# A transformer block with forget-gate attention, spatial gating and feed-forward layers

A Trainium2 kernel in Tile, and a series of changes to it. Each change is traced through the code, then its result is given.

The kernel multiplies fp32 matrices on TensorE as float32r high and low halves, keeping three of the four half products outside the attention, and gathers the results in eight PSUM banks with tags k0 to k7. Query, key and weight data come in by DMA on the SP queue; ScalarE makes most of the high halves and the exponentials, and VectorE and GpSimd make the low halves and the sums. The attention loop runs 96 steps and three more behind them: eight heads of twelve transposed groups each, with the gated branch's matmuls filling in between. Tile gives each tile a slot of its tag and sets every semaphore. `Pace.settle` models the traced instructions, chooses one order per engine, and adds it as edges that must agree with Tile's slots and banks.

## The inputs

The reference program's inputs, by name, type and shape:

~~~text
x: float32 [1, 1024, 1024]
norm_mix_g: float32 [1, 1024]
w_in: float32 [1, 1024, 2568]
b_forget: float32 [1, 8]
gmlp_norm_g: float32 [1, 512]
w_spatial: float32 [1, 8, 128, 128]
b_spatial: float32 [1, 8, 128]
w_out: float32 [1, 1024, 1024]
norm_ffn_g: float32 [1, 1024]
w_up: float32 [1, 1024, 5632]
conv_w: float32 [1, 3, 5632]
conv_b: float32 [1, 5632]
w_down: float32 [1, 2816, 1024]
norm_final_g: float32 [1024]
~~~

## The kernel

This version passes the check below. Parts that the changes do not touch are left out, as marked.

~~~python
from contextlib import ExitStack
import concourse.bass as bass
import concourse.tile as tile
from concourse import mybir
from concourse.masks import make_identity
from concourse._compat import with_exitstack
F32 = mybir.dt.float32
F32R = mybir.dt.float32r
BF16 = mybir.dt.bfloat16
AF = mybir.ActivationFunctionType
ALU = mybir.AluOpType
AX = mybir.AxisListType
P = 128
EPS = 1e-6
BIG = 3.0e38
NFF = 22
WARM = 11
GATE = ((2, 2, 2), (2, 2, 2), (2, 2, 2), (0, 0, 0))
BEHIND = 2
C_G1, C_BS, C_CW = 0, 8, 16
C_CB = C_CW + 44 * 3
C_N = C_CB + 44
SET = {"Exp": 1, "Sqrt": 2, "Gelu_apprx_tanh": 3, "Ln": 4, "Silu": 5}
HOP = 60
class Pace:
    def __init__(self, tc):
        self.tc, self.slot, self.ring, self.prev, self.held = tc, {}, {}, {}, {}
    def keep(self, t, key):
        name = t.tensor.name if hasattr(t, "tensor") else t.name
        self.slot[name] = key
        self.prev[name] = self.held.get(key)
        self.held[key] = name
    def pool(self, p):
        pace = self
        class Paced:
            def tile(self, shape, dt, tag=None, bufs=None, name=None, **kw):
                if tag is None:
                    t = p.tile(shape, dt, name=name, **kw)
                    pace.keep(t, (id(p), name))
                    return t
                n = pace.ring.get((id(p), tag), 0)
                pace.ring[id(p), tag] = n + 1
                b = bufs or 4
                tag = "%s.%d" % (tag, n % b) if b > 1 else tag
                t = p.tile(shape, dt, tag=tag, bufs=1, name=name, **kw)
                pace.keep(t, (id(p), tag))
                return t
            def release(self):
                p.release()
        return Paced()
    def start(self):
        self.first = len(self.tc.nc.cur_bb.bb.instructions)
    def view(self, a):
        ap = getattr(a, "bass_ap", None)
        t = getattr(ap, "tensor", None)
        if t is None:
            return None
        dims = [tuple(d) for d in a.ap]
        if t.name in self.slot:
            if self.slot[t.name][0] in self.banks:
                return t.name, 0, P, 1, True
            step = 1
            for s in t.shape[1:]:
                step *= s
            p0, off = divmod(ap.offset, step)
            n = dims[0][1] if dims[0][0] else 1
            mask, run = 1, 1
            starts = [off]
            rest = sorted((d for d in dims[1:] if d[0]), reverse=True)
            if rest and rest[-1][0] == 1:
                run = rest.pop()[1]
            for s, c in rest:
                starts = [o + s * k for o in starts for k in range(c)]
            mask = 0
            for o in starts:
                mask |= ((1 << run) - 1) << o
# ... lines 77 to 79 left out
    def cost(self, i, eng):
        def size(a):
            n = 1
            for s, c in list(a.ap)[1:]:
                n *= c
            return n
        ins = [a for a in i.ins if getattr(a, "bass_ap", None) is not None]
        outs = [a for a in i.outs if getattr(a, "bass_ap", None) is not None]
        sb = lambda a: a.bass_ap.tensor.name in self.slot and not self.psum(a)
        n = size(outs[0]) if outs else 1
        kind = type(i).__name__
        if "DMA" in kind:
            b = max(size(a) * list(a.ap)[0][1] * 4 for a in ins + outs)
            return 60 if eng == "SP" else 270, b / 330.0 + 1700, b / 330.0
        if eng == "PE":
            m = size(ins[0])
            w = size(ins[1])
            exact = "float32r" not in str(ins[0].dtype) and "float32" in str(ins[0].dtype) and not i.is_transpose
            c = 4 * max(m / 2.4, 25) + 230 if exact else max(m / 2.4 + 13.4, w / 1.2 + 2)
            return c, m / 2.4 + 176, 0
        ptr = sum(1 for a in ins if size(a) == 1 and n > 1)
        if eng == "DVE":
            if "Custom" in kind:
                return n / .96 + 212, n / .96 + 292, 0
            if "Reduce" in kind:
                return size(ins[0]) / .96 + 70, size(ins[0]) / .96 + 150, 0
            if "Reciprocal" in kind:
                return 150 + 6 * n, 150 + 6 * n, 0
            full = [a for a in ins if size(a) > 1 or n == 1]
            if "TensorTensor" not in kind and len(full) < 2 and not ptr:
                d = n / (1.92 if all(sb(a) for a in ins + outs) else .96) + 150
            else:
                d = n / .96 + 146 + (60 if ptr else 0)
            return d - 80, d, 1 if sum(1 for a in full if size(a) > 8 and sb(a)) >= 2 else 0
        if eng == "ACT":
            d = n / 1.2 + (160 if any(self.psum(a) for a in ins) else 195) + 100 * ptr
            return (d + 95, d + 190, 0) if len(outs) > 1 else (d - 100, d, 0)
        if "TensorTensor" in kind:
            return 2.0 * n + 160, 2.17 * n + 180, 1
        return .85 * n + 180, .85 * n + 180, 1
    def psum(self, a):
        return self.slot.get(a.bass_ap.tensor.name, (0, ""))[0] in self.banks
    banks = ()
    def settle(self, rounds=3):
        names = {mybir.EngineType.PE: "PE", mybir.EngineType.DVE: "DVE", mybir.EngineType.Activation: "ACT",
                 mybir.EngineType.Pool: "POOL", mybir.EngineType.SP: "SP"}
        ops, seen, uses, opens = [], {}, {}, {}
        for i in list(self.tc.nc.cur_bb.bb.instructions)[self.first:]:
            eng = names.get(i.engine)
            rd = [v for v in map(self.view, i.ins) if v]
            wr = [v for v in map(self.view, i.outs) if v]
            if eng is None or not wr:
                continue
            k = len(ops)
            if eng == "PE" and not i.start_tensor_calc:
                rd = rd + wr
            deps = set()
            for w, vs in ((False, rd), (True, wr)):
                for name, a, b, m, tile_ in vs:
                    old, keep, hits = seen.setdefault(name, []), [], 0
                    for o in old:
                        hit = o[2] < b and a < o[3] and o[4] & m
                        if hit and (w or o[1]):
                            deps.add(o[0])
                            hits += 1
                        if not (w and hit and a <= o[2] and o[3] <= b and not o[4] & ~m and tile_):
                            keep.append(o)
                    keep.append((k, w, a, b, m))
                    seen[name] = keep
                    if tile_:
                        uses.setdefault(name, set()).add(k)
                        if not hits:
                            opens.setdefault(name, set()).add(k)
            deps.discard(k)
            c = self.cost(i, eng)
            ops.append((i, eng, c, deps, SET.get(str(getattr(i, "func", "")).split(".")[-1], 0) if eng == "ACT" else 0))
        for name, ks in opens.items():
            old = self.prev[name]
            while old is not None and old not in uses:
                old = self.prev[old]
            for k in ks if old is not None else ():
                ops[k][3].update(uses[old] - {k})
        n = len(ops)
        succ = [[] for _ in range(n)]
        for k, o in enumerate(ops):
            for d in o[3]:
                succ[d].append(k)
        line, count = [k for k in range(n) if not ops[k][3]], [len(o[3]) for o in ops]
        for k in line:
            for q in succ[k]:
                count[q] -= 1
                if not count[q]:
                    line.append(q)
        assert len(line) == n, [(ops[k][0].name, str(ops[k][0])) for k in range(n) if count[k]][:4]
        at, t = [0.0] * n, 0.0
        for k, o in enumerate(ops):
            at[k] = t
            if o[1] == "PE":
                t += o[2][0]
        best = None
        for _ in range(rounds):
            due = [0.0] * n
            for k in reversed(line):
                o = ops[k]
                d = at[k] if o[1] == "PE" else at[k] + SLACK
                for s in succ[k]:
                    d = min(d, due[s] - o[2][1] - HOP)
                due[k] = d
            order, start, end = self.run(ops, succ, due)
            if best is None or end < best[0]:
                best = (end, order)
            at = start
        for eng, seq in best[1].items():
            for x, y in zip(seq, seq[1:]):
                self.tc.add_manual_dep(ops[y][0], ops[x][0].name, mybir.DependencyInfo(
                    mybir.DependencyClass.NoSync, mybir.DependencyReason.DATA), reason="order")
        return best[0]
    def run(self, ops, succ, due):
        n = len(ops)
        left = [len(o[3]) for o in ops]
        ready = [0.0] * n
        can = {e: [] for e in ("PE", "DVE", "ACT", "POOL", "SP")}
# ... lines 202 to 206 left out
        for k in range(n):
            if not left[k]:
                can[ops[k][1]].append(k)
        while done < n:
            pick = None
            for e, ks in can.items():
                if not ks:
                    continue
                f = free[e]
                soon = min(max(f, ready[k]) for k in ks)
                k = min((k for k in ks if ready[k] <= soon + LOOK[e]), key=lambda k: (due[k], k))
                s = max(f, ready[k])
                if pick is None or s < pick[0]:
                    pick = (s, k)
            s, k = pick
            i, e, (cad, lat, x), deps, fn = ops[k]
            can[e].remove(k)
            if fn and fn != table:
                s += 1283 if table else 0
                table = fn
            if e in port and x:
                s = max(s, port["POOL" if e == "DVE" else "DVE"])
                port[e] = s + cad
            dma = "DMA" in type(i).__name__
            free[e] = s + cad
            if dma:
                bus = max(s + 300, bus) + x
                fin = bus + 1500
            else:
                fin = s + lat
            start[k] = s
            end = max(end, fin)
            order[e].append(k)
            done += 1
            for q in succ[k]:
                r = s + cad if ops[q][1] == e and not dma else fin + HOP
                if r > ready[q]:
                    ready[q] = r
                left[q] -= 1
                if not left[q]:
                    can[ops[q][1]].append(q)
        return order, start, end
SLACK = 30000.0
LOOK = {"PE": 0.0, "DVE": 0.0, "ACT": 0.0, "POOL": 0.0, "SP": 0.0}
def after(tc, later, earlier):
    tc.add_manual_dep(later.ins, earlier.ins.name, mybir.DependencyInfo(
        mybir.DependencyClass.NoSync, mybir.DependencyReason.DATA), reason="order")
@with_exitstack
def block_kernel(ctx: ExitStack, tc: tile.TileContext, xT, xtok, wuv, wv, wqk, wf, cpk, bfv,
                 ggain, g2r, gfr, wsp, woa, wos, wup, wdn, out):
    nc = tc.nc
    act, dve, pool, pe, sp = nc.scalar, nc.vector, nc.gpsimd, nc.tensor, nc.sync
    pace = Pace(tc)
    cst = pace.pool(ctx.enter_context(tc.tile_pool(name="cst", bufs=1)))
    sml = pace.pool(ctx.enter_context(tc.tile_pool(name="sml", bufs=4)))
    early = pace.pool(tc.alloc_tile_pool(name="early", bufs=1))
    raws = pace.pool(tc.alloc_tile_pool(name="raws", bufs=1, side="right"))
    late = pace.pool(tc.alloc_tile_pool(name="late", bufs=1, side="right"))
    drm = ctx.enter_context(tc.tile_pool(name="drm", bufs=1, space=bass.MemoryType.DRAM))
    psa0 = ctx.enter_context(tc.tile_pool(name="psa", bufs=1, space=bass.MemoryType.PSUM))
    psa = pace.pool(psa0)
    pace.banks = (id(psa0),)
    pace.start()
    pn = {}
    def ring_bank(which, places):
        n = pn.get(which, 0)
        pn[which] = n + 1
        return psa.tile([P, 512], F32, tag="k%d" % places[n % len(places)], bufs=1, name=nm(which))
    uid = [0]
    def nm(s):
        uid[0] += 1
        return f"{s}_{uid[0]}"
    BUFS = {"x1": 2, "x2": 2, "t3": 1, "t2": 1, "t01": 1, "V": 4, "H0": 1, "H1": 1, "H2": 1, "H3": 1, "G0": 1, "G1": 1, "G2": 1, "G3": 1, "wy": 2, "gg": 2,
            "pt": 3, "A": 2, "whl": 4, "raw": 4}
    LATE = ("A", "G0", "G1", "G2", "G3", "whl", "pt")
    hn, gn = [0], [0]
    def sb(tag, shape, dt=F32):
        if tag == "H":
            tag = "H%d" % (hn[0] % 4)
            hn[0] += 1
        if tag == "G":
            tag = "G%d" % (gn[0] % 4)
            gn[0] += 1
        return (raws if tag == "raw" else late if tag in LATE else early).tile(shape, dt, tag=tag, bufs=BUFS[tag], name=nm(tag))
    def bank():
        return ring_bank("b", (0, 1, 2, 3))
    def sbank():
        return ring_bank("s", (4, 5, 6, 7))
    def f32(ap):
        return ap.bitcast(F32)
    cp = cst.tile([P, C_N], F32, name="cp")
# ... lines 298 to 300 left out
    eps = cst.tile([P, 1], F32, name="eps")
    one = cst.tile([P, 1], F32, name="one")
    lim = cst.tile([P, 1], F32, name="lim")
    dve.memset(eps, EPS)
    warm = sb("gg", [P, 512], BF16)
    dve.memset(warm, 0.0)
    act.activation(lim, eps, AF.Copy)
    wps = sbank()
    for _ in range(WARM):
        pe.matmul(wps, warm[:, 0:P], warm, start=True, stop=True)
    dve.memset(one, 1.0)
    dve.memset(lim, BIG)
    ident = cst.tile([P, P], F32, name="ident")
    make_identity(nc, ident)
    maskb = cst.tile([P, P], BF16, name="maskb")
    pool.memset(maskb, 0.0)
    pool.affine_select(out=maskb, in_=maskb, pattern=[[-1, P]], compare_op=ALU.is_ge,
                       fill=BIG, base=0, channel_multiplier=1)
    pad = cst.tile([P, 25], F32, name="pad")
    dve.memset(pad, 0.0)
    ng1 = cst.tile([P, 8], F32, name="ng1")
    dve.tensor_scalar(out=ng1, in0=g1, scalar1=-1.0, scalar2=None, op0=ALU.mult)
    rstd1 = cst.tile([P, 8], F32, name="rstd1")
    ss1 = cst.tile([P, 8], F32, name="ss1")
    qd = drm.tile([8, 2, 64, 1024], F32, name="qd")
    kd = drm.tile([8, 2, 64, 1024], F32, name="kd")
    rbd = drm.tile([8, P], F32, name="rbd")
    ncd = drm.tile([8, 1024], F32, name="ncd")
    vd = drm.tile([2, P, 2, 512], F32, name="vd")
    hpd = drm.tile([8, P, 1024], F32, name="hpd")
    h2d = drm.tile([8, P, 1024], F32, name="h2d")
    hx = drm.tile([NFF // 2, 7, P, 512], F32, name="hx")
    rsd = drm.tile([8, 8, P], F32, name="rsd")
    def split_w(src, hl, hi_eng="act", lo_eng="dve"):
        h, l = hl
# ... lines 336 to 343 left out
    gates = {}
    def behind(inst, key):
        if key in gates:
            after(tc, inst, gates[key])
    def xset(tags):
        return [sb(t, [P, 2, 2, 512], F32R) for t in tags]
    RAW = {n: [sb(t, [P, 2, 512]) for t in tags] for n, tags in (
        ("x21", ("V", "V")), ("x11", ("H", "H")), ("x22", ("x1", "x2")), ("x12", ("t3", "t2")))}
    XS = {n: xset(tags) for n, tags in (("B11", ("V", "V")), ("T2", ("H", "H")), ("B21", ("x1", "x2")))}
    def xs(n, hl, k):
        return XS[n][k // 2][:, hl, k % 2, :]
    def x2(n, hl, j):
        return XS[n][j][:, hl, :, :]
    def gk(k, neg=False):
        return (ng1 if neg else g1)[:, k:k + 1]
    def xr(n, k):
        return RAW[n][k // 2][:, k % 2, :]
    def load_x(n, k, row, hf):
        sp.dma_start(out=xr(n, k), in_=xT[row * P:(row + 1) * P, hf * 512:hf * 512 + 512])
    lo, hi = slice(0, 512), slice(512, 1024)
    RTAG = ("wy", "wy", "whl", "whl", "whl", "whl")
    rn = [0]
    def ring(dt=F32R):
        rn[0] += 1
        return sb(RTAG[(rn[0] - 1) % 6], [P, 2, 512], dt)
    def psq(tag):
        return bank() if tag in "ab" else sbank()
    def own(n, src, k, row):
        act.activation(xs(n, 0, k), src, AF.Copy, scale=gk(row))
        dve.scalar_tensor_tensor(out=xs(n, 1, k), in0=src, scalar=gk(row), in1=f32(xs(n, 0, k)),
                                 op0=ALU.mult, op1=ALU.subtract)
    def hl_of(n, j, src):
        act.copy(x2(n, 0, j), src)
        dve.tensor_tensor(out=x2(n, 1, j), in0=src, in1=f32(x2(n, 0, j)), op=ALU.subtract)
# ... lines 378 to 401 left out
    def tsplit(src, neg=False):
        w = ring()
        if neg:
            act.activation(w[:, 0], src, AF.Copy, scale=-1.0)
# ... lines 406 to 409 left out
        return w
    def tmul(banks, w, n, k, first, apart=False):
        ops = [(m, c) for m in range(4) for c in range(3)]
        for m, c in sorted(ops, key=lambda o: (o[1] > 0, o)) if apart else ops:
            ms = slice(m * P, (m + 1) * P)
            xi, wi = ((0, 0), (0, 1), (1, 0))[c]
            pe.matmul(banks[m], xs(n, xi, k)[:, ms], w[:, wi, :], start=(first and k == 0 and c == 0),
                      stop=(k == 3 and c == 2), skip_group_check=True)
    def tprod(banks, src, n, first, neg=False):
        for k in range(4):
            tmul(banks, tsplit(src(k), neg), n, k, first)
    def gelu(t, tt):
        act.activation(t, t, AF.Gelu_apprx_tanh, scale=rstd1[:, tt:tt + 1])
    B = [bank() for _ in range(4)]
    S = [sbank() for _ in range(4)]
# ... lines 425 to 434 left out
    def values_low(k):
        for i, n in ((0, "B11"), (1, "B21")):
            tmul(B, tsplit(wl[k // 2][:, k % 2, i, :]), n, k, i == 0)
# ... lines 438 to 455 left out
    def sum23(k):
        a11, a21, a22 = ua[k][:, 0, :], gb[k][:, 0, :], gb[k][:, 1, :]
        s2.append(sb("gg", [P, 512]))
        dve.tensor_tensor(out=a11, in0=a21, in1=a11, op=ALU.add)
        dve.tensor_tensor(out=s2[k], in0=a11, in1=a22, op=ALU.add)
    def sum4(k):
        a12 = ua[k][:, 1, :]
        dve.tensor_tensor(out=a12, in0=s2[k], in1=a12, op=ALU.add)
# ... lines 464 to 474 left out
    B, S = S, B
# ... lines 476 to 533 left out
    def product(ps, w, n, first):
        c = 0
        for k in range(4):
            ks = slice(k * P, (k + 1) * P)
            for wi, xi in ((0, 0), (0, 1), (1, 0)):
                pe.matmul(ps, w[:, wi, ks], xs(n, xi, k), start=(first and c == 0), stop=(c == 11),
                          skip_group_check=True)
                c += 1
    class Weights:
        def __init__(self, i):
            self.a, self.b = sb("raw", [P, 2, 512]), sb("raw", [P, 2, 512])
            sp.dma_start(out=self.a, in_=wqk[i, :, 2:4, :])
            sp.dma_start(out=self.b, in_=wqk[i, :, 0:2, :])
            self.w = {}
            self.src = {"A11": self.a[:, 0, :], "A12": self.a[:, 1, :], "A22": self.b[:, 1, :]}
        def split(self, *names):
            for n in names:
                self.w[n] = tsplit(self.src[n])
        def sums(self):
# ... lines 553 to 556 left out
            pool.tensor_tensor(out=a21, in0=a21, in1=a22, op=ALU.add)
            self.src.update({"S3": a11, "S2": s2_, "S1": a21})
        def last_sum(self):
            a12 = self.a[:, 1, :]
            pool.tensor_tensor(out=a12, in0=self.src["S2"], in1=a12, op=ALU.add)
            self.src["S4"] = a12
    W = [Weights(0)]
# ... lines 564 to 580 left out
    def forget():
# ... lines 582 to 601 left out
        for hf in range(2):
            ps = sbank()
            ops = ([("B11", k, k) for k in range(4)] + [("B21", k, 4 + k) for k in range(4)] if hf == 0 else
                   [("B22", k, 8 + k) for k in range(4)] + [("T3", k, 12 + k) for k in range(4)])
            for i, (n, k, wi) in enumerate(ops):
                for s in range(2):
                    pe.matmul(ps[0:64, :], w[:, wi, :], xs(n, s, k), start=(i == 0 and s == 0),
# ... lines 609 to 611 left out
    def forget_sums(c, r, zr):
# ... lines 613 to 620 left out
        dve.tensor_tensor(out=v3(z), in0=v3(z), in1=bfb.unsqueeze(2).to_broadcast((P, 8, 8)), op=ALU.add)
        dve.scalar_tensor_tensor(out=e, in0=z, scalar=-1.0, in1=z, op0=ALU.mult, op1=ALU.max)
        act.activation(e, e, AF.Exp, scale=-1.0)
        act.activation(e, e, AF.Ln, bias=one[:, 0:1])
        dve.tensor_scalar(out=z, in0=z, scalar1=-1.0, scalar2=0.0, op0=ALU.mult, op1=ALU.max)
        dve.tensor_tensor(out=z, in0=z, in1=e, op=ALU.add)
        dve.tensor_copy(lh, z)
# ... lines 628 to 640 left out
    gms = cst.tile([P, 64], F32, name="gms")
    gg = []
    def gate_work():
        for hf in (1, 0):
# ... lines 645 to 652 left out
            dve.reciprocal(r, r)
            if not gg:
                gg.append(sb("gg", [P, 512]))
                sp.dma_start(out=gg[0], in_=ggain.to_broadcast((P, 512)))
# ... lines 657 to 665 left out
    def gate(n):
        for _ in range(n):
            next(gw, None)
# ... lines 669 to 676 left out
            for j in range(2):
                sp.dma_start(out=dst[2 * i + j].rearrange("s d t -> d s t")[:, :, o], in_=t[j * 64:(j + 1) * 64, :, o])
    vgs = []
    def vg_split(c):
        vgs.append(sb("H", [P, 2, 2, 8, 64], F32R))
        for hf in (1, 0):
            src = vgt[hf][:, :, c * P:(c + 1) * P].rearrange("p t (g d) -> p g t d", g=2)
            h = vgs[c][:, 0, :, hf * 4:hf * 4 + 4, :]
            l = vgs[c][:, 1, :, hf * 4:hf * 4 + 4, :]
            act.copy(h, src)
            dve.tensor_tensor(out=l, in0=src, in1=f32(h), op=ALU.subtract)
    def head_loads(h):
        ab, nb = sb("x1", [P, 2, 1024], F32R), sb("x2", [P, 2, 1024], F32R)
        A, B, ck, B2 = ab[:, 0, :], ab[:, 1, :], f32(nb[:, 0, :]), nb[:, 1, :]
        sp.dma_start(out=f32(A), in_=qd[h].rearrange("s d t -> (s d) t"))
        sp.dma_start(out=f32(B), in_=kd[h].rearrange("s d t -> (s d) t"))
        sp.dma_start(out=f32(B2[0:64, :]), in_=kd[h, 1])
        sp.dma_start(out=f32(B2[64:128, :]), in_=kd[h, 0])
        sp.dma_start(out=ck, in_=ncd[h:h + 1, :].to_broadcast((P, 1024)))
        return A, B, ck, B2
    loaded, wvr = {}, []
    def wv_load():
        t = sb("raw", [P, 2, 512])
        sp.dma_start(out=t, in_=wv[len(wvr)])
        wvr.append(t)
    def nxt_of(i):
        if i == 3:
            wv_load()
            wv_load()
            while True:
                yield None
        w = Weights(i + 1)
        W.append(w)
# ... lines 710 to 717 left out
    def qk_step(i, qa, nxt):
# ... lines 719 to 745 left out
        dve.tensor_tensor(out=tk[:, 1, lo], in0=u2, in1=qc, op=ALU.subtract)
        emit(tk, kd, i, 1.0, (lo, hi))
        gate(GATE[i][1])
        qa = next(nxt)
# ... lines 750 to 768 left out
    RTAG = ("whl",) * 6
    w0 = [tsplit(wvr[k][:, 0, :], True) for k in range(4)]
    V = []
    def evac_v(tt, ps):
        if tt % 2 == 0:
            V.append(sb("V", [P, 2, 8, 2, 64], F32R))
        v = V[tt // 2]
        p3 = ps.rearrange("p (h d) -> p h d", h=8)
        act.activation(v[:, tt % 2, :, 0, :], p3, AF.Copy, scale=rstd1[:, tt:tt + 1])
        dve.scalar_tensor_tensor(out=v[:, tt % 2, :, 1, :], in0=p3, scalar=rstd1[:, tt:tt + 1],
                                 in1=f32(v[:, tt % 2, :, 0, :]), op0=ALU.mult, op1=ALU.subtract)
# ... lines 780 to 800 left out
    SGTAG = ("H2", "H3", "H0", "H1")
# ... lines 802 to 810 left out
    def turn_b(c, hf):
        o, ps = slice(hf * 512, hf * 512 + 512), tps[c, hf]
        dve.tensor_tensor(out=sgT[c][:, 1, o], in0=ps, in1=f32(sgT[c][:, 0, o]), op=ALU.subtract)
    vds = []
# ... lines 815 to 817 left out
    SP_ = [4 + (pn["s"] + m) % 4 for m in range(4)]
    S = [sbank() for _ in range(4)]
    def lbank():
        return ring_bank("lg", (0, 1, 2))
    def tbank():
        return ring_bank("tr", (3, SP_[2]))
    def obank():
        return ring_bank("po", (SP_[3],))
    def fbank():
        return ring_bank("fl", (SP_[0], SP_[1]))
    attT = [None] * 4
    attF = [None] * 4
    TTAG = [("gg", "gg"), ("wy", "wy"), ("G0", "G2"), ("G1", "G3")]
    PIECES = [(j, c) for j in range(8) for c in range(0, (j + 1) * P, 512)]
    GROUPS = [(0, k) for k in range(4)] + [(1, k) for k in range(8)]
    class Head:
        def __init__(self, h):
            self.h, self.p, self.hh = h, h // 2, h % 2
            self.A, self.B, self.ck, self.B2 = loaded.pop(h, None) or head_loads(h)
            self.rs = sml.tile([P, 8], F32, tag="rs", name=nm("rs"))
            self.pair, self.t, self.lg, self.pt, self.po, self.mn = {}, {}, {}, {}, {}, {}
# ... lines 839 to 847 left out
        def logits(self, j, c):
            n = (j + 1) * P
            e = min(n, c + 512)
            qs = slice(j * P, (j + 1) * P)
            ps = self.lg[j, c] = lbank()
            pe.matmul(ps[:, 0:e - c], self.A[:, qs], self.B[:, c:e], start=True, stop=False)
            pe.matmul(ps[:, 0:e - c], self.A[:, qs], self.B2[:, c:e], start=False, stop=True)
        def least(self, j, c):
            n, t, ps = (j + 1) * P, self.t[j], self.lg[j, c]
            e = min(n, c + 512)
            m = sml.tile([P, 1], F32, tag="mn%d" % (c // 512), name=nm("mn"))
# ... lines 859 to 862 left out
        def expo(self, j):
            act.activation(self.t[j], self.t[j], AF.Exp, bias=self.mn[j], scale=-1.0, accum_out=self.rs[:, j:j + 1])
        def turn(self, hf, k):
            o = max(0, k - 4 * hf) * P
            ps = tbank()
            for q in range(max(k, 4 * hf), 4 * hf + 4):
                pe.transpose(ps[:, (q - 4 * hf) * P:(q - 4 * hf + 1) * P], self.t[q][:, k * P:(k + 1) * P], ident)
            self.pt[hf, k] = (ps, o)
        def cast(self, hf, k):
            ps, o = self.pt[hf, k]
            pt = sb("pt", [P, 2, 512], F32R)
            act.copy(pt[:, 0, o:512], ps[:, o:512])
            self.pt[hf, k] = (ps, o, pt)
        def lows(self, hf, k):
            ps, o, pt = self.pt[hf, k]
            dve.tensor_tensor(out=pt[:, 1, o:512], in0=ps[:, o:512], in1=f32(pt[:, 0, o:512]), op=ALU.subtract)
        def weigh(self, hf, k):
            _, o, pt = self.pt[hf, k]
            if k == 0:
                self.po[hf] = obank()
            lhs = V[k // 2][:, k % 2, self.h, :, :].rearrange("p s d -> p (s d)")
            for s in range(2):
                pe.matmul(self.po[hf][:, o:512], lhs, pt[:, s, o:512], start=(k == 0 and s == 0),
                          stop=(k == 4 * hf + 3 and s == 1), skip_group_check=True)
        def leave_a(self, hf):
            o, r = slice(hf * 512, hf * 512 + 512), slice(self.hh * 64, self.hh * 64 + 64)
            act.copy(attF[self.p][r, 0, o], self.po[hf][64:128, :])
        def leave_d(self, hf):
            o, r = slice(hf * 512, hf * 512 + 512), slice(self.hh * 64, self.hh * 64 + 64)
            dve.tensor_tensor(out=attF[self.p][r, 0, o], in0=self.po[hf][0:64, :], in1=attF[self.p][r, 0, o], op=ALU.add)
        def sums_a(self):
            dve.reciprocal(self.rs, self.rs)
        def sums_b(self):
            self.ptr = tbank()
            pe.transpose(self.ptr[0:8, 0:P], self.rs, ident)
        def sums_c(self):
            rt = self.pair[0][0:8, 384:512]
            act.copy(rt, self.ptr[0:8, 0:P])
            act.dma_start(out=rsd[self.h], in_=rt)
            sp.dma_start(out=attF[self.p][self.hh * 64:self.hh * 64 + 64, 1, :],
                         in_=rsd[self.h].rearrange("a b -> (a b)").unsqueeze(0).to_broadcast((64, 1024)))
    def pair_end(p, eng):
        attT[p] = sb(("A", "A", "G0", "G2")[p], [P, 2, 1024], F32R)
        f = attF[p]
        for o in (slice(0, 512), slice(512, 1024)):
            eng.tensor_tensor(out=f[:, 0, o], in0=f[:, 0, o], in1=f[:, 1, o], op=ALU.mult)
            yield
            (pool.tensor_copy if eng is pool else act.copy)(attT[p][:, 0, o], f[:, 0, o])
            yield
            eng.tensor_tensor(out=attT[p][:, 1, o], in0=f[:, 0, o], in1=f32(attT[p][:, 0, o]), op=ALU.subtract)
            yield
    class Gated:
        def __init__(self):
            self.q, self.done, self.w, self.hs = [(hf, tt) for hf in range(2) for tt in range(8)], [], {}, {}
            self.ops, self.raw = [], {}
            self.place = sb("t01", [P, 2, 512])
        def load_w(self, hf, kp):
            self.raw[hf, kp] = sb("raw", [P, 2, 512])
            sp.dma_start(out=self.raw[hf, kp], in_=wos[hf, kp])
        def split(self, hf, k):
            w = sb("whl", [P, 2, 512], F32R)
            split_w(self.raw[hf, k // 2][:, k % 2, :], (w[:, 0], w[:, 1]), "act", "pool")
            self.w[hf, k] = w
        def load_x(self, u):
            hf, tt = u
            self.hs[u] = self.place[:, tt % 2, :]
            sp.dma_start(out=self.hs[u], in_=xtok[tt * P:(tt + 1) * P, hf * 512:hf * 512 + 512])
        def some(self, n):
            for m in range(n):
                if not self.ops:
                    if not self.q or self.done:
                        return m
                    u = self.q.pop(0)
                    self.bank = None
                    self.ops = [(u, k, i) for k in range(4) for i in range(3)]
                (u, k, i) = self.ops.pop(0)
                hf, tt = u
                if self.bank is None:
                    self.bank = fbank()
                    if self.q:
                        self.load_x(self.q[0])
                ts_ = slice(tt * P, (tt + 1) * P)
                xi, wi = ((0, 0), (0, 1), (1, 0))[i]
                pe.matmul(self.bank, sgT[k][:, xi, ts_], self.w[hf, k][:, wi, :], start=(k == 0 and i == 0), stop=(k == 3 and i == 2))
                if tt == 7 and hf == 0 and i == 2:
                    self.split(1, k)
                if not self.ops:
                    self.done.append((u, self.bank))
            return n
# ... lines 952 to 958 left out
    def wo_load():
        for k in range(4):
            wraw.append(sb("raw", [P, 1024]))
            sp.dma_start(out=wraw[k], in_=woa[k])
    def wo_split(k, hf, lo_eng):
        if hf == 0:
            if k < 2:
                wo.append([sb("whl", [P, 2, 512], F32R) for _ in range(2)])
            else:
                t = sb(("G1", "G3")[k - 2], [P, 2, 1024], F32R)
                wo.append([t[:, :, j * 512:j * 512 + 512] for j in range(2)])
        w = wo[k][hf]
        split_w(wraw[k][:, hf * 512:hf * 512 + 512], (w[:, 0], w[:, 1]), "act", lo_eng)
    STEPS, FILL_RATE = 96, 2.13
    heads = [Head(0)]
    exps, lates, stream = [], [], [(h, j, c) for h in range(8) for j, c in PIECES]
    FIRST = [PIECES[n] for n in (0, 1, 4, 5, 2, 3, 6, 7, 8, 9, 10, 11)]
    stream = [(0, j, c) for j, c in FIRST] + stream[12:]
    picks, nsel = [], [0]
    for h, j, c in stream:
        if (h, j) not in picks:
            picks.append((h, j))
    def w1(k):
        return tsplit(wvr[k][:, 1, :])
# ... lines 983 to 988 left out
    def piece():
        if not stream:
            return
        h, j, c = stream.pop(0)
        if (j, c) == (0, 0) and 0 < h < 7:
            heads.append(Head(h + 1))
        while nsel[0] < len(picks) and nsel[0] <= picks.index((h, j)) + 1 and picks[nsel[0]][0] < len(heads):
            heads[picks[nsel[0]][0]].select(picks[nsel[0]][1])
            nsel[0] += 1
        heads[h].logits(j, c)
        lates.append((h, j, c))
    def finish_piece():
        for h, j, c in lates:
            if heads[h].least(j, c):
                exps.append((h, j))
        lates.clear()
    def run_exps():
        for h, j in exps:
            heads[h].expo(j)
        exps.clear()
# ... lines 1009 to 1045 left out
    for s in range(STEPS + BEHIND + 1):
# ... lines 1047 to 1051 left out
        hf, k = GROUPS[bg]
        ends = 0 <= b < STEPS and k == 4 * hf + 3
        gated.leave()
        if ends:
            heads[bh].weigh(hf, k)
            heads[bh].leave_a(hf)
            heads[bh].leave_d(hf)
        if s < STEPS:
            heads[h].turn(*GROUPS[g])
            heads[h].cast(*GROUPS[g])
        run_exps()
        if s < STEPS:
            heads[h].lows(*GROUPS[g])
        piece()
        finish_piece()
        if g == 2 and h < 8:
            heads[h].sums_a()
        for m in {0: (0, 1, 2), 1: (3,)}.get(s, ()):
            evac_v(4 + m, S[m])
        acc += FILL_RATE
        acc -= gated.some(int(acc))
        if 0 <= b < STEPS and not ends:
            heads[bh].weigh(hf, k)
        if g == 3 and h < 8:
            heads[h].sums_b()
            heads[h].sums_c()
        if s == 20:
            gated.load_w(1, 0)
            gated.load_w(1, 1)
        if s in (27, 51, 85):
            pe_gen = pair_end((27, 51, 85).index(s), pool)
        if s in range(27, 33) or s in range(51, 57) or s in range(85, 91):
            next(pe_gen)
        if s == 54:
            wo_load()
        if 91 <= s < 95:
            wo_split((s - 91) // 2, (s - 91) % 2, "dve")
        if 95 <= s < 97:
            wo_split(2, s - 95, "pool")
        if s == 96:
            end = pair_end(3, dve)
        if s in (96, 97, 98):
            next(end)
    for _ in end:
        pass
    for hf in range(2):
        wo_split(3, hf, "pool")
    pace.settle()
    ss2 = cst.tile([P, 8], F32, name="ss2")
    early.release()
    upl = tc.alloc_tile_pool(name="upl", bufs=1, reuse_waits="tile")
    xtp = tc.alloc_tile_pool(name="xtp", bufs=1, reuse_waits="tile")
    g2b = xtp.tile([P, 1024], F32, name="g2b")
    sp.dma_start(out=g2b, in_=g2r.to_broadcast((P, 1024)))
    XB = {}
    def xb_tile(pool_, n):
        XB[n] = pool_.tile([P, 2, 4, 512], F32R, tag="x" + n, bufs=1, name="x" + n)
    for n in ("B11", "B21", "T2", "T3"):
        xb_tile(upl, n)
    def ut_(pool_, tag, shape, dt, bufs):
        return pool_.tile(shape, dt, tag=tag, bufs=bufs, name=nm(tag))
    xt = {n: xtp.tile([P, 4, 512], F32, tag="xt" + n, name="xt" + n) for n in ("B11", "B21", "B22")}
    AHEAD = 2
# ... lines 1115 to 1118 left out
        def split(names):
            for n in names:
                t = ut_(upl, "wha", [P, 2, 512], F32R, 4)
                behind(split_w(wr[:, ("A11", "A12").index(n), :], (t[:, 0], t[:, 1])), "sums" if i < AHEAD else "hg")
                out[n] = t
            return out
# ... lines 1125 to 1142 left out
        def split(names):
            for n in names:
                t = ut_(upr, "whb", [P, 2, 512], F32R, 6)
                behind(split_w(src[n], (t[:, 0], t[:, 1])), "sums")
                out[n] = t
            return out
# ... lines 1149 to 1151 left out
    def wmm(tt, hf, ps, ks_):
        ts_ = slice(tt * P, (tt + 1) * P)
        for k in ks_:
            w = wo[k][hf]
# ... lines 1156 to 1158 left out
    def hload(tt):
        h2[tt] = sb("pt", [P, 1024])
        sp.dma_start(out=h2[tt], in_=hpd[tt])
    def hadd(tt, hf, ps):
        o = slice(hf * 512, hf * 512 + 512)
        dve.tensor_tensor(out=h2[tt][:, o], in0=ps, in1=h2[tt][:, o], op=ALU.add)
    def norm2(tt):
# ... lines 1166 to 1172 left out
    def lo_of(n, c, src):
        dve.tensor_tensor(out=XB[n][:, 1, :, c], in0=src, in1=f32(XB[n][:, 0, :, c]), op=ALU.subtract)
    def hl_of(n, c, src):
        act.copy(XB[n][:, 0, :, c], src)
        lo_of(n, c, src)
    def flip(tt):
        c = slice((tt % 4) * P, (tt % 4) * P + P)
        pp = []
        for kh in range(2):
# ... lines 1182 to 1203 left out
    WA = [upw_a(i) for i in range(AHEAD)]
    W = [WA[0][1](("A11", "A12"))]
# ... lines 1206 to 1211 left out
    WB = [upw_b(0, W[0], True), upw_b(1, W[1], True)]
    prev = None
    for tt in (0, 4, 1, 5, 2, 3, 6, 7):
        hload(tt)
# ... lines 1216 to 1223 left out
        norm2(tt)
        if prev is not None:
            flip(prev)
        prev = tt
    late.release()
    upr = tc.alloc_tile_pool(name="upr", bufs=1, side="right", reuse_waits="tile")
    for n in ("T1", "T4", "B22"):
        xb_tile(upr, n)
    def product(ps, w, xb, first, last):
        n = 0
        for k in range(4):
            ks = slice(k * P, (k + 1) * P)
            for wi, xi in ((0, 0), (0, 1), (1, 0)):
                pe.matmul(ps, w[:, wi, ks], xb[:, xi, k, :], start=(first and n == 0), stop=(n == 11),
                          skip_group_check=True)
                n += 1
    def psq(tag):
        return bank() if tag in "ab" else sbank()
    ahead = []
    for i in range(AHEAD):
# ... lines 1244 to 1247 left out
        if i == 0:
            last = flip(7)
            WB[0](("S2", "S3"))
            gates["sums"] = last
    def late_sum(n, src):
        for j in range(2):
            k = slice(2 * j, 2 * j + 2)
            act.copy(XB[n][:, 0, k, :], xt[src][:, k, :])
            dve.tensor_tensor(out=XB[n][:, 1, k, :], in0=xt[src][:, k, :], in1=f32(XB[n][:, 0, k, :]), op=ALU.subtract)
# ... lines 1257 to 1260 left out
    HID = [None] * NFF
# ... lines 1262 to 1268 left out
    def up_a2(i, w, st):
        qa, x1, ha = st
        product(qa, w["A12"], XB["B21"], False, True)
        act.copy(ha[:, 0:512], qa)
# ... lines 1273 to 1335 left out
    pst_ = [tc.alloc_tile_pool(name="pst", bufs=1, reuse_waits="tile")]
# ... lines 1337 to 1369 left out
    dn = tc.alloc_tile_pool(name="dn", bufs=1, reuse_waits="tile")
    NP = NFF // 2
    gfb = dn.tile([P, 1024], F32, name="gfb")
    ssf = dn.tile([P, 8, 2], F32, name="ssf")
    banks = [bank() if j < 4 else sbank() for j in range(8)]
    RING = {"xr": (upl, "sg", 4), "xh": (upl, "wha", 4), "wh": (upr, "whb", 6)}
    def dt_(tag, shape, dt):
        p_, t, n = RING[tag]
        return ut_(p_, t, shape, dt, n)
# ... lines 1379 to 1384 left out
    XI = {"A11": 0, "A12": 1, "A22": 2, "S1": 3, "S2": 4, "S3": 5, "S4": 6}
    def wload(p_, b):
        sp.dma_start(out=wd[p_][:, b, :], in_=wdn[(2 * p_ + b // 2) * P:(2 * p_ + b // 2 + 1) * P, (b % 2) * 512:(b % 2) * 512 + 512])
# ... lines 1388 to 1399 left out
        def step(m, p_, xh, wh):
            ms = slice(m * P, (m + 1) * P)
            for n, (xi, wi) in enumerate(((0, 0), (0, 1), (1, 0))):
                pe.matmul(banks[bk + m], xh[:, xi, ms], wh[:, wi, :], start=(first and p_ == 0 and n == 0),
                          stop=(p_ == NP - 1 and n == 2), skip_group_check=True)
# ... lines 1405 to 1412 left out
    def blk(b):
        return lambda p_: wd[p_][:, b, :]
    def t1(p_):
        d = wd[p_]
        dve.tensor_tensor(out=d[:, 0, :], in0=d[:, 0, :], in1=d[:, 1, :], op=ALU.subtract)
        return d[:, 0, :]
    def t2(p_):
        d = wd[p_]
        dve.tensor_tensor(out=d[:, 0, :], in0=d[:, 3, :], in1=d[:, 0, :], op=ALU.add)
        return d[:, 0, :]
    def t3(p_):
        d = wd[p_]
        dve.tensor_tensor(out=d[:, 1, :], in0=d[:, 3, :], in1=d[:, 1, :], op=ALU.subtract)
        return d[:, 1, :]
    def t4(p_):
        d = wd[p_]
        dve.tensor_tensor(out=d[:, 2, :], in0=d[:, 0, :], in1=d[:, 2, :], op=ALU.subtract)
        return d[:, 2, :]
# ... lines 1431 to 1437 left out
    for tt in range(8):
        y[tt] = dn.tile([P, 1024], F32, name="y%d" % tt)
# ... lines 1440 to 1464 left out
    def gain(tt, half):
        dve.tensor_tensor(out=y[tt][:, half], in0=y[tt][:, half], in1=gfb[:, half], op=ALU.mult)
# ... lines 1467 to 1513 left out
def kernel(**inputs):
# ... lines 1515 to 1519 left out
    args = {n: nc.dram_tensor(n, a.shape, mybir.dt.from_np(a.dtype), kind="ExternalInput").ap()
            for n, a in arrays.items()}
    args["out"] = nc.dram_tensor("out", (1024, 1024), F32, kind="ExternalOutput").ap()
# ... lines 1523 to 1527 left out
~~~

## The check

Each version is built for the chip and then run in the instruction-level simulator with its race detector on. The run must end, and the outputs must be finite and agree with the reference within bounds. A version can fail by a data race (a PSUM bank conflict among them), a semaphore race, a deadlock, NaN or inf, wrong values, a read of memory that it has not written, or a refusal by the build. The simulator fills memory that was never written with NaN and refuses most reads of bytes that still belong to an earlier tile. Tile gives a tile its slot at its first write; tiles of one tag take their slots in the order in which the code first writes them, while other ready work may be reordered; a deadlock over slots is found when the kernel is built.

## Change 1, to the kernel above

~~~diff
--- before.py
+++ after.py
@@ -316,8 +316,6 @@
     pool.memset(maskb, 0.0)
     pool.affine_select(out=maskb, in_=maskb, pattern=[[-1, P]], compare_op=ALU.is_ge,
                        fill=BIG, base=0, channel_multiplier=1)
-    pad = cst.tile([P, 25], F32, name="pad")
-    dve.memset(pad, 0.0)
     ng1 = cst.tile([P, 8], F32, name="ng1")
     dve.tensor_scalar(out=ng1, in0=g1, scalar1=-1.0, scalar2=None, op0=ALU.mult)
     rstd1 = cst.tile([P, 8], F32, name="rstd1")
@@ -689,9 +687,10 @@
         ab, nb = sb("x1", [P, 2, 1024], F32R), sb("x2", [P, 2, 1024], F32R)
         A, B, ck, B2 = ab[:, 0, :], ab[:, 1, :], f32(nb[:, 0, :]), nb[:, 1, :]
         sp.dma_start(out=f32(A), in_=qd[h].rearrange("s d t -> (s d) t"))
-        sp.dma_start(out=f32(B), in_=kd[h].rearrange("s d t -> (s d) t"))
-        sp.dma_start(out=f32(B2[0:64, :]), in_=kd[h, 1])
-        sp.dma_start(out=f32(B2[64:128, :]), in_=kd[h, 0])
+        for r in (slice(0, 64), slice(64, 128)):
+            sp.dma_start(out=f32(B[r, :]), in_=kd[h, 0])
+        for r in (slice(0, 64), slice(64, 128)):
+            sp.dma_start(out=f32(B2[r, :]), in_=kd[h, 1])
         sp.dma_start(out=ck, in_=ncd[h:h + 1, :].to_broadcast((P, 1024)))
         return A, B, ck, B2
     loaded, wvr = {}, []
@@ -1096,7 +1095,7 @@
         pass
     for hf in range(2):
         wo_split(3, hf, "pool")
-    pace.settle()
+    print("SETTLED", pace.settle())
     ss2 = cst.tile([P, 8], F32, name="ss2")
     early.release()
     upl = tc.alloc_tile_pool(name="upl", bufs=1, reuse_waits="tile")
~~~

The change removes `pad` and its memset, loads `kd[h, 0]` into both halves of `B` and `kd[h, 1]` into both halves of `B2`, and prints the result of `settle()`. Two things are to be checked: whether the two matmuls in `logits` still sum all four high and low products, and whether nothing depends on `pad` or the space it held.

`logits` issues two matmuls into one bank: `self.A[:, qs]` against `self.B[:, c:e]` with `start=True`, then against `self.B2[:, c:e]` with `start=False`. `A` holds `qd[h]` with `s` outermost, q0 on partitions 0 to 63 and q1 on 64 to 127. Before, the two contractions gave q0·k0 + q1·k1 and q0·k1 + q1·k0. Now `B` carries k0 in both halves and gives q0·k0 + q1·k0, and `B2` carries k1 twice and gives q0·k1 + q1·k1. The bank receives the same four products, grouped differently.

`slice(0, 64)` and `slice(64, 128)` together cover all 128 partitions of `B` and of `B2`, so the matmuls read no unwritten row. The `x1` and `x2` tiles keep their shapes and slots, and Tile makes each matmul wait for every DMA that writes its operand.

`pad` is a `cst` tile of 25 fp32 values, 100 bytes per partition, under its own name and with no earlier holder in `prev`, and no other printed line names it. The diff takes out the tile and `dve.memset(pad, 0.0)` together, so neither an unwritten tile nor a slot edge remains.

Verdict: it passes the check.

Result: the version passed the check.

## Change 2, to the kernel above

~~~diff
--- before.py
+++ after.py
@@ -1072,7 +1072,7 @@
         acc -= gated.some(int(acc))
         if 0 <= b < STEPS and not ends:
             heads[bh].weigh(hf, k)
-        if g == 3 and h < 8:
+        if g == 2 and h < 8:
             heads[h].sums_b()
             heads[h].sums_c()
         if s == 20:
@@ -1096,7 +1096,7 @@
         pass
     for hf in range(2):
         wo_split(3, hf, "pool")
-    pace.settle()
+    print("SETTLED", pace.settle())
     ss2 = cst.tile([P, 8], F32, name="ss2")
     early.release()
     upl = tc.alloc_tile_pool(name="upl", bufs=1, reuse_waits="tile")
~~~

The change moves the calls to `sums_b` and `sums_c` from `g == 3` to `g == 2` and prints the result of `settle()`. Two things are to be checked: whether `self.rs` holds its finished reciprocals when `sums_b` transposes it, and whether no later `turn` needs `pair[0][0:8, 384:512]` once `sums_c` has written it.

`sums_a` stays at `g == 2`, behind the same `run_exps()`, so it inverts the same eight columns as in the kernel above. `sums_b` now follows it in the same step, on the same `heads[h]`. Its transpose reads the bytes of `self.rs` that `dve.reciprocal` wrote, which is a read after a write for `settle()` and for Tile, and it sees finished reciprocals. Its `tbank` tile also fits: the ring has two places, `turn` of this step holds one with its `cast` and `lows` already issued, and the other held the previous step's group, read by its own `cast` and `lows` one step earlier.

`turn` reads row `q` only for `k` up to `q`. Row 0 is last read at `g` 0, row 1 at `g` 1 and row 2 at `g` 2, ahead of `sums_c` in that step. From `g` 3 on the turns read row 3's last block and rows 4 to 7. Row `j` is `(j + 1) * P` wide, so rows 0 and 1 fill 128 + 256 = 384 columns, and the scratch starts at column 384. No later transpose needs it.

Verdict: it passes the check.

Result: the version passed the check.

## Change 3, on top of change 2

This one passes the check and is taken as given; later changes start from it.

~~~diff
--- before.py
+++ after.py
@@ -1072,7 +1072,7 @@
         acc -= gated.some(int(acc))
         if 0 <= b < STEPS and not ends:
             heads[bh].weigh(hf, k)
-        if g == 2 and h < 8:
+        if g == 3 and h < 8:
             heads[h].sums_b()
             heads[h].sums_c()
         if s == 20:
~~~

## Change 4, on top of change 3

~~~diff
--- before.py
+++ after.py
@@ -141,15 +141,10 @@
                         hit = o[2] < b and a < o[3] and o[4] & m
                         if hit and (w or o[1]):
                             deps.add(o[0])
-                            hits += 1
                         if not (w and hit and a <= o[2] and o[3] <= b and not o[4] & ~m and tile_):
                             keep.append(o)
                     keep.append((k, w, a, b, m))
                     seen[name] = keep
-                    if tile_:
-                        uses.setdefault(name, set()).add(k)
-                        if not hits:
-                            opens.setdefault(name, set()).add(k)
             deps.discard(k)
             c = self.cost(i, eng)
             ops.append((i, eng, c, deps, SET.get(str(getattr(i, "func", "")).split(".")[-1], 0) if eng == "ACT" else 0))
~~~

The change removes from `settle()` the counting of `hits` and the statements that fill `uses` and `opens`. Two things are to be checked: whether the first write of each tile is still ordered after every use of the tile that held its slot before, and whether the emitted per-engine order forms no cycle with Tile's slot releases.

`opens` is still created as `{}`, but nothing fills it, so `for name, ks in opens.items()` runs zero times. `seen` is keyed by tile name, and a new tile finds no entry there. `wo_load` therefore has no predecessor: SP takes it in 60 ns once its earlier loads are out. The high half of `wo_split(0, 0)` on ACT then waits only for that load. First writes are no longer ordered behind the slot's earlier tile.

Before `evac_v(4, S[0])`, PE has four `Weights` of seven operands, 12 matmuls of 227 ns each, about 76 µs. ACT spends 522 ns on one such split per 2.7 µs of matmuls. With `LOOK` 0 an idle ACT takes any ready work, so the copy precedes that evacuation.

`whl` has four slots, and the four tiles before `wo` are `w[1, 0]` to `w[1, 3]`. The copy waits for the second-half units to read them. Those units need banks `SP_[0]` and `SP_[1]`, held by `S[0]` and `S[1]` until `evac_v` on ACT, which the emitted order puts behind the copy. The circle is closed.

Verdict: it deadlocks.

Result: the version deadlocked.

~~~text
DeadlockException: Deadlock detected!
  line 1518, in kernel: with tile.TileContext(nc) as tc:
~~~
